# A change to a kernel

A Trainium2 kernel in raw Bass. Each change is traced through the code before it is run; then its result is given, and at the end why.

## The inputs

From the reference program:

~~~python
D_MODEL = 1024
BATCH = 1
SEQ = 512
DEPTH = 2
DEC_BATCH = 8
DEC_SEQ = 1
PAST_LEN = 2048
PAGE_SIZE = 128
N_A_LAYERS = DEPTH // 2
N_B_LAYERS = DEPTH - N_A_LAYERS
D_FF = 2816
HG_HEADS = 8
HG_DK = D_MODEL // HG_HEADS
HG_DV = D_MODEL // HG_HEADS
HG_CHUNK = 64
MLA_HEADS = 8
QK_NOPE = 128
QK_ROPE = 64
V_HEAD = 128
KV_RANK = 256
Q_RANK = 384
ROPE_THETA = 10000.0
Q_BLOCK = 128
EPS = 1e-6
SM_SCALE = (QK_NOPE + QK_ROPE) ** -0.5
kernel_name = 'hgrn2_mla_yoco_macaron_step'
_drawn_inputs = setup_inputs
def setup_inputs(seed: int = 0) -> dict:
    key = jax.random.key(seed)
    ks = iter(jax.random.split(key, 40))
    D = D_MODEL
    n_pages = PAST_LEN // PAGE_SIZE
    n_pool = (DEC_BATCH * n_pages * 5) // 4
    def nrm(shape, scale):
        return scale * jax.random.normal(next(ks), shape, jnp.float32)
    def gain(shape):
        return 1.0 + nrm(shape, 0.02)
    page_table = jax.random.permutation(next(ks), n_pool)[: DEC_BATCH * n_pages]
    page_table = page_table.reshape(DEC_BATCH, n_pages).astype(jnp.int32)
    return {
        'x_prompt': nrm((BATCH, SEQ, D), 1.0),
        'x_sample': nrm((DEC_BATCH, DEC_SEQ, D), 1.0),
        'c_prompt': nrm((BATCH, D), 1.0),
        'c_sample': nrm((DEC_BATCH, D), 1.0),
        'state_hgrn': nrm((N_A_LAYERS, DEC_BATCH, HG_HEADS, HG_DK, HG_DV), 0.5),
        'cache_ckv': nrm((n_pool, PAGE_SIZE, KV_RANK), 1.0),
        'cache_krope': nrm((n_pool, PAGE_SIZE, QK_ROPE), 1.0),
        'page_table': page_table,
        'w_ada': nrm((DEPTH, D, 9 * D), 0.5 * D ** -0.5),
        'b_ada': nrm((DEPTH, 9 * D), 0.02),
        'g_norm': gain((DEPTH, 3, D)),
        'w_ffn_gu': nrm((DEPTH, 2, D, 2 * D_FF), D ** -0.5),
        'w_ffn_down': nrm((DEPTH, 2, D_FF, D), D_FF ** -0.5),
        'hg_w_in': nrm((N_A_LAYERS, D, 4 * D), D ** -0.5),
        'hg_lb': nrm((N_A_LAYERS + 1, D), 0.5),
        'hg_g_out': gain((N_A_LAYERS, D)),
        'hg_w_out': nrm((N_A_LAYERS, D, D), D ** -0.5),
        'kv_w_ada': nrm((D, 2 * D), 0.5 * D ** -0.5),
        'kv_b_ada': nrm((2 * D,), 0.02),
        'kv_g_norm': gain((D,)),
        'kv_w_down': nrm((D, KV_RANK + QK_ROPE), D ** -0.5),
        'kv_g_latent': gain((KV_RANK,)),
        'kv_w_uk': nrm((KV_RANK, MLA_HEADS, QK_NOPE), KV_RANK ** -0.5),
        'kv_w_uv': nrm((KV_RANK, MLA_HEADS, V_HEAD), KV_RANK ** -0.5),
        'q_w_down': nrm((N_B_LAYERS, D, Q_RANK), D ** -0.5),
        'q_g_norm': gain((N_B_LAYERS, Q_RANK)),
        'q_w_up': nrm((N_B_LAYERS, Q_RANK, MLA_HEADS, QK_NOPE + QK_ROPE), Q_RANK ** -0.5),
        'attn_w_out': nrm((N_B_LAYERS, MLA_HEADS * V_HEAD, D), (MLA_HEADS * V_HEAD) ** -0.5),
        'g_final': gain((D,)),
    }
def setup_inputs(seed=0):
    import zlib
    import numpy as np
    out = dict(_drawn_inputs(seed))
    spreads = {}
    factors = {'cache_ckv': 5.157,
     'cache_krope': 8.0,
     'g_norm': 3.114,
     'hg_g_out': 8.0,
     'kv_g_norm': 8.438,
     'kv_g_latent': 8.012,
     'q_g_norm': 8.0,
     'g_final': 2.732,
     'kv_b_ada': 2.759}
    for name, (base, spread) in spreads.items():
        noise = np.random.default_rng([zlib.crc32(name.encode()), seed]).standard_normal(out[name].shape)
        drawn = base * np.exp(spread * noise) if base else spread * noise
        out[name] = __import__('jax').numpy.asarray(drawn.astype(out[name].dtype))
    for name, factor in factors.items():
        out[name] = (out[name] * factor).astype(out[name].dtype)
    return out
~~~

## The kernel

This version passes the check below. Parts that the changes do not touch are left out, as marked.

~~~python
from contextlib import ExitStack, contextmanager
import concourse.bass as bass
from concourse import mybir
F32 = mybir.dt.float32
F32R = mybir.dt.float32r
U32 = mybir.dt.uint32
I32 = mybir.dt.int32
ALU = mybir.AluOpType
ACT = mybir.ActivationFunctionType
AX_X = mybir.AxisListType.X
P = 128
D = 1024
KD = D // P
NP = 512
NS = 8
NT = NP + NS
HT = NT // 2
DFF = 2816
MF = DFF // P
MFA = 12
MFB = MF - MFA
H = 8
KV = 256
RK = KV // P
RQ = 384
QK = RQ // P
ROPE = 64
PAST = 2048
PAGE = 128
NPG = PAST // PAGE
SEQS = 1 + NS
EPS = 1e-6
SM_SCALE = (P + ROPE) ** -0.5
RAW = 4
AHEAD = 2
SLOT = 2048
LAND = 64
ADA_W = 256
ADA_L = 9 * D // ADA_W
C_L0, C_KV, C_L1 = 0, 72, 88
NMOD = 160
V_NORM, V_FINAL, V_KVN, V_LAT, V_Q, V_HG, V_LB = 0, 48, 56, 64, 66, 69, 77
NVEC = 93
NEG = -3.0e38
K_ID, K_ROT, K_CAUS, K_COMB, K_NEW, K_END = 0, 128, 256, 384, 400, 464
ADA_FIRST = 14
ADA_FFN = MF
ADA_TAIL = ADA_L - ADA_FFN - H
def _stream():
    def ffn(with_ada):
        out = []
        for mn in (MFA, MFB):
            out += [SLOT] * (mn * (2 if with_ada else 1)) + [mn // 2 * 256] * 8
        return out
    return ([SLOT] * ADA_FIRST + ffn(True) + [SLOT] * (4 * H + ADA_TAIL + 4) + ffn(True) + [SLOT, KD * P] + ffn(False)
            + [SLOT, KD * P] + [QK * 384, RK * 256, RK * 256] * 4 + [RK * D] + [SLOT] * 4 + ffn(False))
STREAM = _stream()
SLOTS = len(STREAM)
class Tally:
    def __init__(self):
        self.n, self.per, self.i = {}, {}, None
    def add(self, key, by=1):
        self.n[key] = self.n.get(key, 0) + by
    def at(self, key, extra=0, times=1):
        v = self.n.get(key, 0) * times + extra
        if self.i is not None and self.per.get(key, 0):
            return self.i * (self.per[key] * times) + v
        return v
    def words(self, k):
        passes = range(self.count if self.i is not None else 1)
        assert len({STREAM[k + n * self.per.get("split", 0)] for n in passes}) == 1, k
        return STREAM[k]
    @contextmanager
    def loop(self, eng, count, per):
        before = dict(self.n)
        with eng.Fori(0, count) as i:
            self.i, self.per, self.count = i, per, count
            yield i
        self.i = None
        for k in list(self.n):
            step = self.n[k] - before.get(k, 0)
            assert step == per.get(k, 0), (k, step, per.get(k, 0))
            self.n[k] = before.get(k, 0) + count * step
        self.per = {}
def hgrn_events(project):
    t = (lambda a, n: [("tiles", a, n)]) if project else (lambda a, n: [])
    ada = (lambda j: [("ada", j, 0)]) if project else (lambda j: [])
    comb = (lambda j: [("comb", j, 0)]) if project else (lambda j: [])
    g = lambda kind, j=0: [(kind, j, 0)]
    return (g("vt") + t(0, 3) + g("level", 0) + t(3, 3) + g("level", 1) + t(6, 3) + g("level", 2) + t(9, 3)
            + g("level", 3) + t(12, 2) + g("outer", 0) + t(14, 2) + ada(0) + g("level", 4) + t(16, 2) + comb(0)
            + g("level", 5) + t(18, 2) + g("outer", 1) + t(20, 2) + g("level", 6) + t(22, 2) + g("level", 7)
            + t(24, 2) + g("kt") + t(26, 2) + g("state") + t(28, 2) + g("out") + t(30, 2) + ada(1)
            + g("outs") + comb(1))
def last_events():
    events, out, h = hgrn_events(False), [], 0
    for e in events:
        out.append(e)
        if e[0] in ("level", "outer") and h < H - 1:
            out.append(("norm", h, 0))
            h += 1
    return out + [("norm", n, 0) for n in range(h, H + 1)]
def project_events():
    return [("fresh", 0, 16), ("ada", 0, 0), ("tiles", 16, 8), ("comb", 0, 0), ("tiles", 24, 8), ("ada", 1, 0),
            ("comb", 1, 0)]
def build(nc, a, y_prompt, y_sample, st_prompt, st_sample, ckv_prompt, kr_prompt, ckv_sample, kr_sample):
    ctx = ExitStack()
    with ctx:
        at = [(nc.sbuf_base + 63) // 64 * 64]
        def place(name, shape, dt=F32, where=None):
            words = 1
            for s in shape[1:]:
                words *= s
            off = at[0] if where is None else where
            if where is None:
                at[0] += (4 * words + 63) // 64 * 64
            return nc.alloc_sbuf_tensor_at(name, list(shape), dt, offset=off)
        def group(first, *parts):
            out, off = [], first
            for name, shape, dt in parts:
                words = 1
                for s in shape[1:]:
                    words *= s
                out.append(place(name, shape, dt, off))
                off += (4 * words + 63) // 64 * 64
            return out, off
        def sem(name):
            return ctx.enter_context(nc.semaphore(name))
# ... lines 129 to 131 left out
        raw = [place(f"raw{r}", [P, SLOT]) for r in range(RAW)]
        w_lo = [place(f"w_lo{r}", [P, SLOT], F32R, at[0] - 4 * SLOT * (RAW - r)) for r in range(RAW)]
        w_hi = place("w_hi", [P, RAW, SLOT], F32R)
# ... lines 135 to 191 left out
        (qc_hi, qc_lo, qn, qrz, qr, kn, vh, ukt), e8 = group(
            pages_end, ("qc_hi", [P, QK, NT], F32R), ("qc_lo", [P, QK, NT], F32R),
            ("qn", [P, 2, NT], F32), ("qrz", [P, NT], F32), ("qr", [P, 2, NT], F32), ("kn", [P, 2, NP], F32),
            ("vh", [P, 4, 2 * P], F32), ("ukt", [P, 2, RK, P], F32))
# ... lines 196 to 211 left out
        ps = ctx.enter_context(nc.psum_tensor("ps", [P, 8, 512], F32))
        pair = [ps[:, 2 * b:2 * b + 2, 0:HT] for b in range(3)]
        def two(ap):
            return ap.rearrange("p (h n) -> p h n", h=2)
# ... lines 216 to 221 left out
        split_done = sem("lo_half_written")
# ... lines 223 to 245 left out
        gate_read = sem("gate_chunk_read")
        up_read = sem("up_chunk_read")
        hid_done = sem("hidden_chunk_split")
        res_done = sem("residual_chunk_multiplied")
        x_upd = sem("x_chunk_updated")
# ... lines 251 to 324 left out
        def _(sp):
            T = Tally()
            def slot(loads):
                k = T.n.get("slot", 0)
                r = k % RAW
                if k >= RAW:
                    sp.wait_ge(slot_used, T.at("slot", 1 - RAW))
                for dst, src in loads(raw[r][:]):
                    sp.dma_start(dst, src).then_inc(landed[r], LAND // len(loads(raw[r][:])))
                T.add("slot")
            def columns(view, col, width, k0=0, kn=KD):
                h = (kn + 1) // 2
                def loads(w):
                    d = w[:, 0:kn * width].rearrange("p (k n) -> p k n", k=kn)
                    return [(d[:, 0:h, :], view[:, k0:k0 + h, bass.ds(col, width)]),
                            (d[:, h:kn, :], view[:, k0 + h:k0 + kn, bass.ds(col, width)])]
                return slot(loads)
            def gate_up(view, m):
                def loads(w):
                    d = w.rearrange("p (k g n) -> p k g n", k=KD, g=2)
                    return [(d[:, :, g, :], view[:, :, g, bass.ds(m * P, P)]) for g in range(2)]
                return slot(loads)
            def ada_run(view, first, n):
                for j in range(min(4, n)):
                    columns(view, (first + j) * ADA_W, ADA_W)
                full = max(0, n - 4) // 4
                if full:
                    with T.loop(sp, full, {"slot": 4}) as i:
                        for j in range(4):
                            columns(view, i * (4 * ADA_W) + (first + 4 + j) * ADA_W, ADA_W)
                for j in range(4 + 4 * full, n):
                    columns(view, (first + j) * ADA_W, ADA_W)
            def ffn(l, j, ada=None):
                for m0, mn, kn in ((0, MFA, MFA // 2), (MFA, MFB, MFB // 2)):
                    if ada is not None:
                        view, first = ada
                        with T.loop(sp, mn // 2, {"slot": 4}) as i:
                            for q in range(2):
                                gate_up(gu_v[l, j], i * 2 + (m0 + q))
                                columns(view, i * (2 * ADA_W) + (first + m0 + q) * ADA_W, ADA_W)
                    else:
                        with T.loop(sp, mn // 4, {"slot": 4}) as i:
                            for q in range(4):
                                gate_up(gu_v[l, j], i * 4 + (m0 + q))
                        for q in range(mn // 4 * 4, mn):
                            gate_up(gu_v[l, j], m0 + q)
                    with T.loop(sp, 2, {"slot": 4}) as i:
                        for q in range(2):
                            for s in range(2):
                                columns(dn_v[l, j], i * 512 + q * 256, 256, m0 + s * kn, kn)
            def hgrn_project(h):
                def loads(w, g0=0):
                    d = w.rearrange("p (k g n) -> p k g n", k=KD, g=2)
                    return [(d[:, :, g, :], hg_v[:, :, g0 + g, bass.ds(h * P, P)]) for g in range(2)]
                slot(loads)
                columns(kvada_v, h * ADA_W, ADA_W)
                slot(lambda w: loads(w, 2))
                columns(ada_v[1], h * ADA_W, ADA_W)
# ... lines 383 to 401 left out
                def loads(w, hp=hp):
                    d = w[:, 0:QK * 384].rearrange("p (k n) -> p k n", k=QK)
                    out = []
                    for s in range(2):
                        out.append((d[:, :, s * P:(s + 1) * P], qu_v[:, :, 2 * hp + s, 0:P]))
                        out.append((d[:, :, 256 + s * ROPE:256 + (s + 1) * ROPE], qu_v[:, :, 2 * hp + s, P:P + ROPE]))
                    return out
# ... lines 409 to 414 left out
            def pages(seq, q):
                sp.wait_ge(pages_used, T.at("seq", 1))
                for p in range(NPG):
                    v = sp.value_load(pt_sb[0:1, bass.ds(seq * NPG + p, 1)], min_val=0, max_val=top)
                    sp.dma_start(pg[q][:, p, :], ckv_pages[:, bass.ds(v, 1), :].rearrange("p a r -> p (a r)")
                                 ).then_inc(pages_in[q][2 * p // NPG], 16)
                    sp.dma_start(pgk[q][:, p, :], kr_pages[:, bass.ds(v, 1), :].rearrange("p a r -> p (a r)")
                                 ).then_inc(pages_in[q][2 * p // NPG], 16)
                T.add("seq")
# ... lines 424 to 438 left out
        def _(pool):
            T = Tally()
# ... lines 441 to 462 left out
            def head_in(h, q):
                pool.dma_start(ss[:, q, :, :], st_in_v[bass.ds(h, 1)].rearrange("a k b v -> k (a b) v")
                               ).then_inc(ss_in[q], 16)
# ... lines 466 to 508 left out
        def _(pe):
            T = Tally()
            def split():
                pe.wait_ge(split_done, T.at("slot", 1))
            def slabs(kn, width):
                b = T.n.get("slot", 0) % RAW
                return (w_hi[:, b, 0:kn * width].rearrange("p (k n) -> p k n", k=kn),
                        w_lo[b][:, 0:kn * width].rearrange("p (k n) -> p k n", k=kn))
            def tile(out, wh, wl, xh, xl, start, stop):
                for t in range(2):
                    c = slice(t * HT, (t + 1) * HT)
                    pe.matmul(out[:, t, :], wh, xh[:, c], start=start, stop=False)
                    pe.matmul(out[:, t, :], wh, xl[:, c], start=False, stop=False)
                    mm = pe.matmul(out[:, t, :], wl, xh[:, c], start=False, stop=stop)
                return mm
            def chunk(out, hi, lo, col, xh, xl, kn, fresh=False):
                for k in range(kn):
                    if fresh:
                        pe.wait_ge(hn_done, T.at("hn", k + 1))
                    mm = tile(out, hi[:, k, col:col + P], lo[:, k, col:col + P], xh[:, k, :], xl[:, k, :],
                              k == 0, k == kn - 1)
                return mm
            def ada():
                hi, lo = slabs(KD, ADA_W)
                if T.n.get("ada", 0) or T.i is not None:
                    pe.wait_ge(rows_copied, T.at("ada"))
                split()
                for k in range(KD):
                    pe.matmul(ps[0:18, 6, 0:ADA_W], sc18[:, k, :], hi[:, k, :], start=(k == 0), stop=False)
                    mm = pe.matmul(ps[0:18, 6, 0:ADA_W], sc18[:, k, :], lo[:, k, :], start=False, stop=(k == 7))
                mm.then_inc(slot_used, 1)
                T.add("slot")
                T.add("ada")
            def ada_comb():
                pe.wait_ge(rows_copied, T.at("ada"))
                if T.n.get("comb", 0) or T.i is not None:
                    pe.wait_ge(mods_added, T.at("comb"))
                for j in range(2):
                    mm = pe.matmul(ps[:, 7, j * SEQS:(j + 1) * SEQS], rows[:, j * P:(j + 1) * P], comb,
                                   start=True, stop=True)
                mm.then_inc(comb_done, 1)
                T.add("comb")
# ... lines 551 to 558 left out
                            ada()
                            ada_comb()
                for j in range(4 + 4 * full, n):
                    ada()
                    ada_comb()
            def sum_squares(n, out=2):
                for c in range(n):
                    pe.wait_ge(sq_done, T.at("sq", c + 1))
                    for t in range(2):
                        mm = pe.matmul(pair[out][:, t, :], ones[:], sq[:, c % 2, t * HT:(t + 1) * HT],
                                       start=(c == 0), stop=(c == n - 1))
                    mm.then_inc(stats_done, 1)
                T.add("sq", n)
                T.add("root")
            def x_squares():
                pe.wait_ge(xsq_added, T.at("xn", KD, KD))
                for t in range(2):
                    mm = pe.matmul(pair[2][:, t, :], ones[:], rstd[:, t * HT:(t + 1) * HT], start=True, stop=True)
                mm.then_inc(x_stats, 1)
                T.add("xn")
            def fresh_pair(hi, lo):
                for k in range(KD):
                    pe.wait_ge(hn_done, T.at("hn", k + 1))
                    ends = []
                    for m in range(2):
                        c = slice(m * P, (m + 1) * P)
                        ends.append(tile(pair[m], hi[:, k, c], lo[:, k, c], hn_hi[:, k, :], hn_lo[:, k, :], k == 0,
                                         k == KD - 1))
                T.add("hn", KD)
                return ends
            def hidden(fresh=False, combine=False):
                hi, lo = slabs(KD, 2 * P)
                split()
                pe.wait_ge(gate_read, T.at("up", 1))
                if fresh:
                    pe.wait_ge(up_read, T.at("up", 1))
                    gate_end, up_end = fresh_pair(hi, lo)
                    gate_end.then_inc(gate_done, 1)
                    up_end.then_inc(slot_used, 1)
                    T.add("up")
                    T.add("slot")
                    return
                chunk(pair[0], hi, lo, 0, hn_hi, hn_lo, KD).then_inc(gate_done, 1)
                if combine:
                    ada_comb()
                pe.wait_ge(up_read, T.at("up", 1))
                chunk(pair[1], hi, lo, P, hn_hi, hn_lo, KD).then_inc(slot_used, 1)
                T.add("up")
                T.add("slot")
            def down(kn):
                with T.loop(pe, 2, {"slot": 4, "res": 4}):
                    for q in range(2):
                        for s in range(2):
                            hi, lo = slabs(kn, 256)
                            split()
                            for m in range(2):
                                if s == 0:
                                    pe.wait_ge(x_upd, T.at("res", m + 1))
                                for k in range(kn):
                                    c = slice(m * P, (m + 1) * P)
                                    mm = tile(pair[m], hi[:, k, c], lo[:, k, c], hid_hi[:, s * kn + k, :],
                                              hid_lo[:, s * kn + k, :], s == 0 and k == 0, s == 1 and k == kn - 1)
                                if s == 1 and m == 0:
                                    mm.then_inc(res_done, 1)
                            mm.then_inc(slot_used, 1)
                            T.add("slot")
                        T.add("res", 2)
            def ffn(with_ada):
                for half, mn in ((0, MFA), (1, MFB)):
                    pe.wait_ge(x_upd, T.at("res", 2))
                    by_hand = 2 if with_ada else mn % 4 or 4
                    for m in range(by_hand):
                        hidden(half == 0 and m == 0, with_ada and (half or m))
                        if with_ada:
                            ada()
                    if with_ada:
                        with T.loop(pe, (mn - 2) // 2, {"slot": 4, "up": 2, "ada": 2, "comb": 2}):
                            for q in range(2):
                                hidden(False, True)
                                ada()
                    else:
                        with T.loop(pe, (mn - by_hand) // 4, {"slot": 4, "up": 4}):
                            for q in range(4):
                                hidden()
                    T.add("hid", mn)
                    pe.wait_ge(hid_done, T.at("hid"))
                    down(mn // 2)
                if with_ada:
                    ada_comb()
            def out_projection(fresh):
                for s in range(4):
                    hi, lo = slabs(KD, 256)
                    split()
                    if fresh and s == 0:
                        pe.wait_ge(x_upd, T.at("res", 2))
                        ends = fresh_pair(hi, lo)
                    for m in range(2):
                        if fresh and s == 0:
                            mm = ends[m]
                        else:
                            pe.wait_ge(x_upd, T.at("res", m + 1))
                            mm = chunk(pair[m], hi, lo, m * P, hn_hi, hn_lo, KD)
                        mm.then_inc(slot_used if m else res_done, 1)
                    T.add("slot")
                    T.add("res", 2)
            def hgrn_step(events, q, first):
                def att():
                    b = T.n.get("att", 0) % 2
                    pe.wait_ge(att_read[b], T.at(f"att{b}", 1))
                    T.add("att")
                    T.add(f"att{b}")
                    return ps[:, 4 + b, :], att_done[b]
                for kind, j, n in events:
                    if kind == "fresh":
                        split()
                        i_end, f_end = fresh_pair(*slabs(KD, 2 * P))
                        i_end.then_inc(proj_mid, 1)
                        f_end.then_inc(slot_used, 1)
                        T.add("slot")
                    elif kind == "tiles":
                        for idx in range(j, j + n):
                            c, k = divmod(idx, KD)
                            hi, lo = slabs(KD, 2 * P)
                            if k == 0:
                                if c == 0:
                                    split()
                                    if not first:
                                        pe.wait_ge(i_read, T.at("proj"))
                                elif c == 1:
                                    if not first:
                                        pe.wait_ge(g_read, T.at("proj"))
                                elif c == 2:
                                    split()
                                    pe.wait_ge(q_read, T.at("proj", 1))
                                else:
# ... lines 694 to 717 left out
                    elif kind == "level":
# ... lines 719 to 721 left out
                        for c in range(4):
                            s = slice(c * P, (c + 1) * P)
                            mm = pe.matmul(out[:, s], kk[:, q, s], qs[:, q, s], start=True, stop=True)
                        mm.then_inc(done, 1)
# ... lines 726 to 745 left out
                    elif kind == "out":
                        out, done = att()
                        for c in range(4):
                            s = slice(c * P, (c + 1) * P)
                            if c == 1:
                                pe.wait_ge(st_done, T.at("head", 1))
# ... lines 752 to 951 left out
            def turn(g, q):
                b = 4 * (g % 2)
                pe.wait_ge(ct_copied_a, T.at("ct", g + 1))
                pe.wait_ge(ct_copied_d, T.at("ct", g + 1))
                for p in range(4):
                    for r in range(RK):
                        pe.transpose(ps[:, b + r, p * P:(p + 1) * P], pg[q][:, 4 * g + p, r * P:(r + 1) * P], ident)
                    mm = pe.transpose(ps[0:ROPE, b + 2, p * P:(p + 1) * P], pgk[q][:, 4 * g + p, :], ident)
                mm.then_inc(ct_t, 1)
            def scores(g, q):
                pe.wait_ge(ct_copied_a, T.at("ct", g + 3))
                pe.wait_ge(ct_copied_d, T.at("ct", g + 3))
                if g >= 2:
                    pe.wait_ge(sc_copied, T.at("ct", g - 1))
                o = ps[0:H, 3 + 4 * (g % 2), :]
                for r in range(RK):
                    pe.matmul(o, qsamp[:, q, r, :], cts[g % 2][:, r, :], start=(r == 0), stop=False)
                pe.matmul(o, qsamp[0:ROPE, q, 2, :], cts[g % 2][0:ROPE, 2, :], start=False, stop=True
                          ).then_inc(sc_mul, 1)
            def first_turns(q):
                pe.wait_ge(pages_in[q][0], T.at(f"seq{q}", 16 * NPG, 16 * NPG))
                T.add(f"seq{q}")
                turn(0, q)
                turn(1, q)
# ... lines 976 to 1045 left out
        def _(act):
            T = Tally()
            def split_hi():
                k = T.n.get("split", 0)
                if k == SLOTS:
                    return
                r = k % RAW
                turns = LAND * (k // RAW + 1)
                if T.i is not None:
                    turns = T.i * (LAND * T.per["split"] // RAW) + turns
                act.wait_ge(landed[r], turns)
                n = T.words(k)
                act.activation(w_hi[:, r, 0:n], raw[r][:, 0:n], ACT.Copy).then_inc(hi_done, 1)
                T.add("split")
            def ada():
                split_hi()
                act.wait_ge(slot_used, T.at("slot", 1))
                if T.n.get("ada", 0):
                    act.wait_ge(comb_done, T.at("ada"))
                act.activation(rows[:], ps[0:2 * SEQS, 6, 0:ADA_W], ACT.Copy).then_inc(rows_copied, 1)
                T.add("slot")
                T.add("ada")
            def ada_run(n):
                for j in range(min(4, n)):
                    ada()
                full = max(0, n - 4) // 4
                if full:
                    with T.loop(act, full, {"slot": 4, "split": 4, "ada": 4}):
                        for j in range(4):
                            ada()
                for j in range(4 + 4 * full, n):
                    ada()
            def squares(n, source):
                for c in range(n):
                    src = source(c)
                    if T.n.get("sq", 0) + c >= 2:
                        act.wait_ge(stats_done, T.at("sq", c - 1))
                    act.activation(sq[:, c % 2, :], src, ACT.Square).then_inc(sq_done, 1)
                T.add("sq", n)
            def take_root(n, out=2):
                act.wait_ge(stats_done, T.at("sq"))
                act.activation(two(root[:]), pair[out], ACT.Sqrt, scale=1.0 / (n * P), bias=eps[:, 0:1]
                               ).then_inc(root_done, 1)
            def x_square(c, wait=None):
                if wait is not None:
                    act.wait_ge(*wait)
                if T.n.get("xn", 0) or c >= 2:
                    act.wait_ge(xsq_added, T.at("xn", c - 1, KD))
                act.activation(sq[:, c % 2, :], x[:, c, :], ACT.Square).then_inc(xsq_done, 1)
            def updated(c):
                return x_upd, T.at("res", 3 + c)
            def x_root_of():
                act.wait_ge(x_stats, T.at("xn", 1))
                act.activation(two(root[:]), pair[2], ACT.Sqrt, scale=1.0 / D, bias=eps[:, 0:1]).then_inc(x_root, 1)
                T.add("xn")
            def norm(base, fresh=True):
                if fresh:
                    x_root_of()
                for c in range(KD):
                    act.wait_ge(tn_done, T.at("hn", c + 1))
                    if c >= 2:
                        act.wait_ge(hn_done, T.at("hnd", c - 1))
                    mod = dict(scale=amod[:, c, 0:1], bias=mods[:, base + c, 0:1])
                    act.activation(tt[:, c % 2, 0:NP], tn[:, c % 2, 0:NP], ACT.Identity, **mod)
                    act.activation(hn_hi[:, c, 0:NP], tn[:, c % 2, 0:NP], ACT.Identity, **mod).then_inc(aff_done, 1)
                T.add("hn", KD)
                T.add("hnd", KD)
            def hidden():
                split_hi()
                act.wait_ge(gate_done, T.at("up", 1))
                if T.n.get("up", 0) >= 2:
                    act.wait_ge(up_read, T.at("up"))
                act.activation(two(sg[:, T.n.get("up", 0) % 2, :]), pair[0], ACT.Silu).then_inc(gate_read, 1)
                T.add("up")
                T.add("slot")
            def ffn(with_ada):
                for half, mn in ((0, MFA), (1, MFB)):
                    by_hand = 2 if with_ada else mn
                    for m in range(by_hand):
                        hidden()
                        if with_ada:
                            ada()
                    if with_ada:
                        with T.loop(act, (mn - 4) // 2, {"slot": 4, "split": 4, "up": 2, "ada": 2}):
                            for q in range(2):
                                hidden()
                                ada()
                        for m in range(2):
                            hidden()
                            ada()
                    for c in range(KD):
                        split_hi()
                        T.add("slot")
                        if half and c % 2:
                            x_square(c - 1, updated(c - 1))
                            x_square(c, updated(c))
                    T.add("res", KD)
            def out_projection():
                for c in range(0, KD, 2):
                    split_hi()
                    T.add("slot")
                    x_square(c, updated(c))
                    x_square(c + 1, updated(c + 1))
                T.add("res", KD)
            def hgrn_step(events, q, h):
                def att():
                    b = T.n.get("att", 0) % 2
                    T.add("att")
                    T.add(f"att{b}")
                    return ps[:, 4 + b, :], att_done[b], T.at(f"att{b}"), att_read[b]
# ... lines 1156 to 1302 left out
            def att():
                b = T.n.get("att", 0) % 2
                T.add("att")
                T.add(f"att{b}")
                return ps[:, 4 + b, :], att_done[b], T.at(f"att{b}"), att_read[b]
            for hp in range(4):
# ... lines 1309 to 1321 left out
                act.wait_ge(q_done, 4 * hp + 4)
                act.activation(kn[:], ps[:, 0:2, :], ACT.Copy).then_inc(q_copied, 1)
                src, done, count, read = att()
                act.wait_ge(done, count)
# ... lines 1326 to 1351 left out
            def copy_pages(g):
                b = 4 * (g % 2)
                act.wait_ge(ct_t, T.at("ct", g + 1))
                act.activation(cts[g % 2][:, 0:2, :], ps[:, b:b + 2, :], ACT.Copy).then_inc(ct_copied_a, 1)
            def copy_scores(g):
                act.wait_ge(sc_mul, T.at("ct", g + 1))
                act.activation(srow[:, g * 512:(g + 1) * 512], ps[0:H, 3 + 4 * (g % 2), :], ACT.Copy
                               ).then_inc(sc_copied, 1)
# ... lines 1360 to 1374 left out
                if more:
                    copy_pages(0)
                    copy_pages(1)
            copy_pages(0)
            copy_pages(1)
            with T.loop(act, NS // 2 - 1, per):
                sequence(True)
                sequence(True)
            sequence(True)
            sequence(False)
            T.add("slot")
            out_projection()
            norm(C_L1 + 48)
            ffn(False)
            x_root_of()
            for w in range(10):
                t, half = divmod(w, 2)
                act.wait_ge(y_t, w + 1)
                if t in (2, 3) and half == 0:
                    act.wait_ge(y_out[t % 2], 16)
                n = P if t < 4 else NS
                dst = ynat[:, t % 2, half * 512:(half + 1) * 512] if t < 4 else yns[:, half * 512:(half + 1) * 512]
                act.activation(dst, ps[0:n, 4 + w % 4, :], ACT.Copy).then_inc(y_copied, 1)
        @block.vector
        def _(dve):
            T = Tally()
            def link(ins):
                ins.then_inc(chain, 1)
                T.add("chain")
                dve.wait_ge(chain, T.at("chain"))
            def split_lo():
                k = T.n.get("split", 0)
                if k == SLOTS:
                    return
                r = k % RAW
                dve.wait_ge(hi_done, T.at("split", 1))
                n = T.words(k)
                dve.tensor_tensor(w_lo[r][:, 0:n], raw[r][:, 0:n], w_hi[:, r, 0:n], ALU.subtract).then_inc(split_done, 1)
                T.add("split")
            def add_mods(col):
                dve.wait_ge(comb_done, T.at("comb", 1))
                dve.tensor_tensor(mods[:, bass.ds(col, 2), :], ps[:, 7, 0:2 * SEQS].rearrange("p (c s) -> p c s", c=2),
                                  bias[:, bass.ds(col, 2)].unsqueeze(2).broadcast_to([P, 2, SEQS]), ALU.add
                                  ).then_inc(mods_added, 1)
                T.add("comb")
            def ada(col):
                split_lo()
                T.add("slot")
                add_mods(col)
            def ada_run(first, n):
                for j in range(min(4, n)):
                    ada(2 * (first + j))
                full = max(0, n - 4) // 4
                if full:
                    with T.loop(dve, full, {"slot": 4, "split": 4, "comb": 4}) as i:
                        for j in range(4):
                            ada(i * 8 + 2 * (first + 4 + j))
                for j in range(4 + 4 * full, n):
                    ada(2 * (first + j))
            def split_act(src, hi, lo, done=None):
                link(dve.tensor_copy(hi, src))
                ins = dve.tensor_tensor(lo, src, hi, ALU.subtract)
                if done is not None:
                    ins.then_inc(done, 1)
            def add_square(c):
                dve.wait_ge(xsq_done, T.at("xn", c + 1, KD))
                if c == 0:
                    return
                if c >= 2:
                    dve.wait_ge(xsq_added, T.at("xn", c, KD))
                first = sq[:, 0, :] if c == 1 else rstd[:]
                dve.tensor_tensor(rstd[:], first, sq[:, c % 2, :], ALU.add).then_inc(xsq_added, 2 if c == 1 else 1)
            def norm(base, gain, gate_base, factor, fresh=True):
                dve.wait_ge(mods_added, T.at("comb"))
                dve.scalar_tensor_tensor(amod[:], mods[:, base + KD:base + 2 * KD, :], 1.0,
                                         vec[:, gain:gain + KD].unsqueeze(2).broadcast_to([P, KD, SEQS]), ALU.add, ALU.mult)
                if gate_base is not None:
                    if T.n.get("res", 0):
                        dve.wait_ge(x_upd, T.at("res", 2, 2))
                    dve.tensor_scalar(gate[:], mods[:, gate_base:gate_base + KD, :].rearrange("p c s -> p (c s)"),
                                      factor, None, ALU.mult)
                if fresh:
                    add_square(KD - 1)
                    T.add("xn")
                    dve.wait_ge(x_root, T.at("xn"))
                    link(dve.reciprocal(rstd[:], root[:]))
                for c in range(KD + 1):
# ... lines 1462 to 1471 left out
                    else:
                        dve.wait_ge(aff_done, T.at("hn", c))
                        dve.tensor_tensor(hn_lo[:, c - 1, 0:NP], tt[:, (c - 1) % 2, 0:NP], hn_hi[:, c - 1, 0:NP],
                                          ALU.subtract).then_inc(hn_done, 1)
                T.add("hn", KD)
            def hidden(m, col=None):
                split_lo()
                if col is not None:
                    add_mods(col)
                dve.wait_ge(slot_used, T.at("slot", 1))
                dve.wait_ge(gate_read, T.at("up", 2))
                if T.n.get("up", 0):
                    dve.wait_ge(hid_done, T.at("up"))
                dve.tensor_tensor(two(hf[:]), pair[1], two(sg[:, T.n.get("up", 0) % 2, :]), ALU.mult).then_inc(up_read, 1)
                dve.wait_ge(up_read, T.at("up", 2))
                split_act(hf[:].unsqueeze(1), hid_hi[:, bass.ds(m, 1), :], hid_lo[:, bass.ds(m, 1), :], hid_done)
                T.add("up")
                T.add("slot")
            def residual(c, m):
                if m == 0:
                    dve.wait_ge(res_done, T.at("res", 1))
                else:
                    dve.wait_ge(slot_used, T.at("slot", 1))
# ... lines 1495 to 1501 left out
                dve.tensor_tensor(xc[:, :, NP:NT], xc[:, :, NP:NT], t9[:, m, 0:NS].unsqueeze(1), ALU.add
                                  ).then_inc(x_upd, 1)
            def down(squares):
                for c in range(0, KD, 2):
                    split_lo()
                    T.add("slot")
                    split_lo()
                    for m in range(2):
                        residual(c + m, m)
                        if squares and c + m >= 2:
                            add_square(c + m - 1)
                    T.add("slot")
                    T.add("res")
            def ffn(col=None):
                done = 0
                def with_ada(m):
                    hidden(m, col + 2 * (done - 1) if done else None)
                    split_lo()
                    T.add("slot")
                for half, mn in ((0, MFA), (1, MFB)):
                    if col is None:
                        for m in range(mn):
                            hidden(m)
                    else:
                        for m in range(2):
                            with_ada(m)
                            done += 1
                        with T.loop(dve, (mn - 4) // 2, {"slot": 4, "split": 4, "up": 2, "comb": 2, "chain": 2}) as i:
                            for q in range(2):
                                hidden(i * 2 + (2 + q), i * 4 + (col + 2 * (done - 1 + q)))
                                split_lo()
                                T.add("slot")
                        done += mn - 4
                        for m in range(mn - 2, mn):
                            with_ada(m)
                            done += 1
                    down(half == 1)
                if col is not None:
                    add_mods(col + 2 * (done - 1))
            def out_projection():
                for s in range(4):
                    split_lo()
                    for m in range(2):
                        residual(2 * s + m, m)
                        if 2 * s + m >= 2:
                            add_square(2 * s + m - 1)
                    T.add("slot")
                    T.add("res")
            def hgrn_step(events, q, h, hnext, ada_cols):
                def att():
                    b = T.n.get("att", 0) % 2
                    T.add("att")
                    T.add(f"att{b}")
                    return ps[:, 4 + b, :], att_done[b], T.at(f"att{b}"), att_read[b]
                for kind, j, n in events:
                    if kind in ("tiles", "fresh"):
                        if j % 16 == 0:
                            split_lo()
                        for c in range(4):
                            if not j < 8 * (c + 1) <= j + n:
                                continue
                            if c == 0:
                                dve.wait_ge(act_part, T.at("proj", 1, 2))
                                dve.tensor_tensor(two(qs[:, 1 - q, :]), pair[0], two(sgq[:]), ALU.mult).then_inc(q_read, 1)
                            elif c == 1:
                                dve.wait_ge(f_read, T.at("proj", 1))
                                lb, ub = low[:, 0, bass.ds(hnext, 1)], low[:, 1, bass.ds(hnext, 1)]
                                dve.tensor_scalar(fg[:, 1 - q, :], s1[:], ub, lb, ALU.mult, ALU.add)
                                dve.tensor_scalar(kk[:, 1 - q, :], s2[:], ub, None, ALU.mult).then_inc(fk_done, 1)
                                T.add("slot")
                            elif c == 3:
                                dve.wait_ge(act_part, T.at("proj", 2, 2))
                                dve.tensor_tensor(gg[:, bass.ds(hnext, 1), :].rearrange("p a (h n) -> p (a h) n", h=2),
                                                  pair[1], two(sgg[:]), ALU.mult).then_inc(g_read, 1)
                                T.add("slot")
                                T.add("proj")
                    elif kind == "norm":
                        hgrn_norm(j)
                    elif kind == "ada":
                        split_lo()
                        T.add("slot")
                    elif kind == "comb":
                        add_mods(ada_cols[j])
                    elif kind == "level":
                        src, done, count, read = att()
                        dve.wait_ge(done, count)
                        qh, kh, fh = qs[:, q, 0:NP], kk[:, q, 0:NP], fg[:, q, 0:NP]
                        if j == 0:
                            link(dve.memset(attn[:], 0.0))
# ... lines 1591 to 1607 left out
                    elif kind == "state":
# ... lines 1609 to 1612 left out
                        for c in range(1, 4):
                            ins = dve.scalar_tensor_tensor(st[:, c, :], st[:, c - 1, :], tot[:, NP - 8 + c:NP - 7 + c],
                                                           src[:, c * P:(c + 1) * P], ALU.mult, ALU.add)
                            if c < 3:
                                link(ins)
                        ins.then_inc(st_done, 1)
                        dve.wait_ge(st_done, T.at("head", 1))
                        dve.sem_inc(read, 1)
                    elif kind == "outer":
# ... lines 1622 to 1626 left out
                        for b in range(4):
                            t = 4 * j + b
                            ins = dve.scalar_tensor_tensor(ss[:, q, t, :], ss[:, q, t, :], fg[:, q, NP + t:NP + t + 1],
                                                           kvo[:, b, :], ALU.mult, ALU.add)
                        ins.then_inc(ss_done, 1)
                    elif kind in ("vt", "kt", "out", "outs"):
                        att()
# ... lines 1634 to 1636 left out
            def hgrn_norm(h):
                if h < ADA_TAIL:
                    split_lo()
                    T.add("slot")
                if h >= 1:
# ... lines 1642 to 1652 left out
            def small_norm(chunks, n, gain, hi, lo):
                dve.wait_ge(root_done, T.at("root", 1))
                T.add("root")
                link(dve.reciprocal(tn[:, 1, :], root[:]))
                for c in range(n):
                    link(dve.scalar_tensor_tensor(chunks[:, c, :], chunks[:, c, :], vec[:, gain + c:gain + c + 1],
                                                  tn[:, 1, :], ALU.mult, ALU.mult))
                    split_act(chunks[:, c, :], hi[:, c, :], lo[:, c, :])
            dve.sem_inc(up_read, 1)
            dve.sem_inc(x_upd, 2)
            dve.sem_inc(ss_done, 1)
            dve.sem_inc(ct_copied_d, 2)
# ... lines 1665 to 1673 left out
            link(dve.tensor_copy(sc18[:, :, 0:SEQS], scv))
            dve.tensor_tensor(sc18[:, :, SEQS:], scv, sc18[:, :, 0:SEQS], ALU.subtract).then_inc(sc_done, 1)
            dve.wait_ge(start_c, 2)
            dve.tensor_tensor(low[:, 0, :], vec[:, V_LB:V_LB + H], vec[:, V_LB + H:V_LB + 2 * H], ALU.subtract
# ... lines 1678 to 1733 left out
            def att():
                b = T.n.get("att", 0) % 2
                T.add("att")
                T.add(f"att{b}")
                return ps[:, 4 + b, :], att_done[b], T.at(f"att{b}"), att_read[b]
            for hp in range(4):
# ... lines 1740 to 1747 left out
                for s in range(2):
                    rp = slice(s * ROPE, (s + 1) * ROPE)
                    ins = dve.tensor_tensor(qr[rp, s, :], qr[rp, s, :], tn_m[rp, :], ALU.add)
                ins.then_inc(rope_done, 1)
                split_lo()
                T.add("slot")
# ... lines 1754 to 1792 left out
            def copy_rope(g):
                dve.wait_ge(ct_t, T.at("ct", g + 1))
                dve.tensor_copy(cts[g % 2][0:ROPE, 2, :], ps[0:ROPE, 4 * (g % 2) + 2, :]).then_inc(ct_copied_d, 1)
            def queries(seq, q):
                for r in range(RK):
                    dve.tensor_copy(qsamp[:, q, r, :].unsqueeze(1), ql[:, r, bass.ds(seq, 1), :])
                dve.tensor_copy(qsamp[0:ROPE, q, RK, :].unsqueeze(1), qrs[:, bass.ds(seq, 1), :]).then_inc(qs_ready, 1)
# ... lines 1800 to 1834 left out
            link(dve.tensor_copy(hn_hi[:, :, NP:NT], heads))
            dve.tensor_tensor(hn_lo[:, :, NP:NT], heads, hn_hi[:, :, NP:NT], ALU.subtract).then_inc(os_split, 1)
            out_projection()
            norm(C_L1 + 48, V_NORM + 40, C_L1 + 64, 0.5)
# ... lines 1839 to 1845 left out
_INS = ["x_prompt", "x_sample", "c_prompt", "c_sample", "state_hgrn", "cache_ckv", "cache_krope", "page_table", "w_ada",
# ... lines 1847 to 1849 left out
_OUTS = [(1, NP, D), (NS, 1, D), (1, 1, H, P, P), (1, NS, H, P, P), (1, NP, KV), (1, NP, ROPE), (NS, 1, KV),
         (NS, 1, ROPE)]
def _tables():
# ... lines 1853 to 1855 left out
    half = ROPE // 2
# ... lines 1857 to 1872 left out
    ang = (pos[None, :] * np.tile(freq, 4)[:, None]).astype(np.float32)
    rotary = np.stack([np.cos(ang), np.sin(ang)], axis=1).astype(np.float32)
    return {"consts": c, "level_masks": masks, "rotary": rotary}
def kernel(**inputs):
# ... lines 1877 to 1884 left out
    for name, a in given.items():
        arrays[f"in_{name}"] = a
        aps[name] = nc.dram_tensor(f"in_{name}", a.shape, _mybir.dt.from_np(a.dtype), kind="ExternalInput").ap()
    outs = [nc.dram_tensor(f"out_{i}", s, _mybir.dt.float32, kind="ExternalOutput").ap() for i, s in enumerate(_OUTS)]
# ... lines 1889 to 1892 left out
~~~

## The check

Each version is built for the chip and then run in the instruction-level simulator with its race detector on. The run must end, and the outputs must be finite and agree with the reference within bounds. A version can fail by a data race, a semaphore race, a deadlock, NaN or inf, wrong values, a read of memory that it has not written, or a refusal by the build. The simulator fills memory that was never written with NaN and refuses most reads of bytes that still belong to an earlier tile.

## Change 1, to the kernel above

~~~diff
--- before.py
+++ after.py
@@ -586,11 +586,14 @@
                                          k == KD - 1))
                 T.add("hn", KD)
                 return ends
-            def hidden(fresh=False, combine=False):
+            def hidden(fresh=False, combine=False, first=False):
                 hi, lo = slabs(KD, 2 * P)
                 split()
                 pe.wait_ge(gate_read, T.at("up", 1))
+                if first:
+                    pe.wait_ge(x_upd, T.at("res", 1))
                 if fresh:
+                    pe.wait_ge(x_upd, T.at("res", 2))
                     pe.wait_ge(up_read, T.at("up", 1))
                     gate_end, up_end = fresh_pair(hi, lo)
                     gate_end.then_inc(gate_done, 1)
@@ -602,6 +605,8 @@
                 if combine:
                     ada_comb()
                 pe.wait_ge(up_read, T.at("up", 1))
+                if first:
+                    pe.wait_ge(x_upd, T.at("res", 2))
                 chunk(pair[1], hi, lo, P, hn_hi, hn_lo, KD).then_inc(slot_used, 1)
                 T.add("up")
                 T.add("slot")
@@ -611,6 +616,8 @@
                         for s in range(2):
                             hi, lo = slabs(kn, 256)
                             split()
+                            if q == 0:
+                                pe.wait_ge(hid_done, T.n["hid"] - (0 if s else kn))
                             for m in range(2):
                                 if s == 0:
                                     pe.wait_ge(x_upd, T.at("res", m + 1))
@@ -625,10 +632,9 @@
                         T.add("res", 2)
             def ffn(with_ada):
                 for half, mn in ((0, MFA), (1, MFB)):
-                    pe.wait_ge(x_upd, T.at("res", 2))
                     by_hand = 2 if with_ada else mn % 4 or 4
                     for m in range(by_hand):
-                        hidden(half == 0 and m == 0, with_ada and (half or m))
+                        hidden(half == 0 and m == 0, with_ada and (half or m), m == 0)
                         if with_ada:
                             ada()
                     if with_ada:
@@ -641,7 +647,6 @@
                             for q in range(4):
                                 hidden()
                     T.add("hid", mn)
-                    pe.wait_ge(hid_done, T.at("hid"))
                     down(mn // 2)
                 if with_ada:
                     ada_comb()
@@ -1402,15 +1407,18 @@
                 ins.then_inc(chain, 1)
                 T.add("chain")
                 dve.wait_ge(chain, T.at("chain"))
-            def split_lo():
+            def split_lo(part=None):
                 k = T.n.get("split", 0)
                 if k == SLOTS:
                     return
                 r = k % RAW
                 dve.wait_ge(hi_done, T.at("split", 1))
                 n = T.words(k)
-                dve.tensor_tensor(w_lo[r][:, 0:n], raw[r][:, 0:n], w_hi[:, r, 0:n], ALU.subtract).then_inc(split_done, 1)
-                T.add("split")
+                c = {None: slice(0, n), 0: slice(0, n // 2), 1: slice(n // 2, n)}[part]
+                ins = dve.tensor_tensor(w_lo[r][:, c], raw[r][:, c], w_hi[:, r, c], ALU.subtract)
+                if part != 0:
+                    ins.then_inc(split_done, 1)
+                    T.add("split")
             def add_mods(col):
                 dve.wait_ge(comb_done, T.at("comb", 1))
                 dve.tensor_tensor(mods[:, bass.ds(col, 2), :], ps[:, 7, 0:2 * SEQS].rearrange("p (c s) -> p c s", c=2),
@@ -1555,8 +1563,10 @@
                     return ps[:, 4 + b, :], att_done[b], T.at(f"att{b}"), att_read[b]
                 for kind, j, n in events:
                     if kind in ("tiles", "fresh"):
-                        if j % 16 == 0:
+                        if j == 16 or kind == "fresh":
                             split_lo()
+                        elif j in (6, 9):
+                            split_lo(j // 9)
                         for c in range(4):
                             if not j < 8 * (c + 1) <= j + n:
                                 continue
~~~

### Trace

1. Hunks in order.
   - `hidden` on PE gains `first`. It waits for `x_upd` at `res+1` before the gate chunk (`pair[0]`, banks 0-1) and at `res+2` before the up chunk (`pair[1]`, banks 2-3). The fresh path waits for `res+2`.
   - `down` gains a `hid_done` wait when `q == 0`: `hid - kn` for s=0 and `hid` for s=1.
   - `ffn` loses `x_upd` at `res+2` before each half and passes `m == 0` as `first`.
   - `ffn` loses `pe.wait_ge(hid_done, T.at("hid"))` before `down`.
   - `split_lo` on DVE takes `part`: halves of `w_lo[r]`, with `split_done` raised only on None or part 1.
   - `hgrn_step` on DVE moves the split of `j == 0` to parts at j=6 and j=9. Splits at j=16 and at "fresh" remain.

2. Can the gate chunk overwrite residual data? `dve.sem_inc(x_upd, 2)` seeds the count, and each `residual` adds 1. After `res` earlier residuals the final value is `res+2`, so `res+1` means that only the last one (m=1, which reads `pair[1]`) may be outstanding. The gate chunk writes `pair[0]` only. The up chunk waits for `res+2`. In the fresh path both pairs wait for `res+2` before `fresh_pair`. All `x_upd` increments come from DVE in one sequence. This hunk is ordered.

3. Are the new `hid_done` numbers right? For half 0, mn=12 and kn=6, with `T.add("hid", mn)` already executed. In the first ffn hid=12: s=0 waits for 6 and reads `hid_hi` 0..5; s=1 waits for 12 and reads 6..11. For half 1, mn=10 and kn=5: hid=22, so the waits are 17 and 22, and s=0 reads 0..4. `T.n["hid"]` does not change inside the loop; the second trip repeats a wait that is already met. The hidden operands themselves are covered.

4. What else did the removed wait order? DVE's `hidden` raises `hid_done` after its multiply has read `pair[1]`, and that multiply follows `dve.wait_ge(gate_read, T.at("up", 2))`. So `hid_done >= 12` also said that ACT had finished the last Silu out of `pair[0]` and DVE the last multiply out of `pair[1]`. `down` begins with `tile(pair[m], ...)`, with start at k=0, into those same banks. Does another wait still say this?

5. The candidates for s=0, m=0 of the first `down` after hidden 11 are `split()`, `hid_done >= 6`, and `x_upd` at `res+1`.
   - `hid_done >= 6` speaks of hidden 5.
   - `x_upd` is at its seed of 2 with `res` 0, so the waits for 1 and 2 are met from the start.
   - `up_read`: PE's own up chunk 11 waited for `T.at("up", 1)` = 12. With the seed of 1 that covers multiplies 0..10, not 11.
   - `ada()` between them waits for `rows_copied` of the preceding ada, which ACT issued before Silu 11.

   That leaves `split()`.

6. Does `split_done` for the down slot come after multiply 11? If splitting ran level with the slots, DVE would split the down slot in `down`, after hidden 11, and the answer would be yes. The code shows a lead: `AHEAD = 2`, and both split helpers have `if k == SLOTS: return`, which would be needless with no lead. The loops agree. ACT and DVE use `(mn - 4) // 2` trips, leaving two hidden/ada pairs by hand, while PE runs `(mn - 2) // 2`. With a lead of two, four trips starting at local slot 4 split local slots 6..21. A fifth would split 22..25, where 24 and 25 are down slots of 1536 words, and `words` would assert. The priming itself is in a left-out place.

7. Call the first down slot d. In the with-ada ffn, hidden 11 is slot d-2 and ada 11 is d-1. DVE's first line in `hidden(11)` is `split_lo()`, which splits slot d before the waits on `slot_used` and `gate_read` and before the multiply. ACT's `split_hi()` likewise precedes Silu 11. So `split_done` for d can be reached while Silu 11 and multiply 11 are both pending. The answer to step 6 is no. In `ffn(False)` it is earlier still: slot d is split in hidden 10.

8. Follow the machine. PE ends gate chunk 11 and raises `gate_done`. It runs up chunk 11 and raises `slot_used`, runs ada 11, then starts `down` with a write to `pair[0]`. ACT may still be reading `pair[0]` in Silu 11: no chain runs from `gate_read` of hidden 11 to that matmul. After the m=0 chunk, PE writes `pair[1]`; DVE reads `pair[1]` only after the `slot_used` of up chunk 11, and no wait joins its `up_read` to the matmul. The s=1 wait for `hid` comes after both s=0 writes. The Trainium skill's PSUM page says the hardware does not arbitrate a TensorE write against a ScalarE or VectorE access of one bank and quadrant, and asks for a semaphore guard by bank. Here the addresses coincide too. That is an unordered write after read, although in time the long up chunk and ada may hide the first pair.

9. Half 1 has the same gap. Hidden 9 is its last, s=0 waits for 17, which names hidden 4 of that half, and `x_upd` names residuals of the earlier `down`. Later trips of the down loop are protected: their s=0 matmuls wait for residuals, which follow the hidden work on DVE.

10. Does the moved hgrn split starve PE? With the lead of two, the split formerly at j=0 serves the slot whose `split()` PE performs at c == 2, idx 16. Parts at j=6 and j=9 precede that in DVE's event order, and j=9 comes before `outer` 0. Level events between them need PE work at idx below 12 only. No cycle appears.

11. Are the halves sound? For 2048 words the slices are 0..1023 and 1024..2047. `w_lo[r]` lies on `raw[r]`, so part 0 overwrites only raw words that part 1 does not read. Both parts wait for the same `hi_done`, and `k` advances at part 1 only. Project events use "fresh", 16 and 24, and split at the first two as before. Part 0 carries no increment of its own; DVE queues are FIFO, and level work with `link` waits sits between the parts. The lines inside `level` are partly left out, but nothing printed makes this a stronger fault.

12. Weighing: the `x_upd` rearrangement, the hidden counts and the split halves hold. The removed `hid_done` wait was also the guard for the last gate and up reads, and the split that could replace it is issued two slots early. The missing order exists on every schedule, from the first ffn on. The forecast is a data race in PSUM banks 0-3 between the first `down` matmuls and the last hidden chunk's Silu or multiply.

Verdict before the run: it fails with a data race (chance of passing: 7 in 100).

### Result

The version failed with a data race.

~~~text
PsumBankConflict: PSUM bank conflict (core 0): PE WRITE(ps) and the earlier Activation READ(ps) both use PSUM bank 0, partitions 0-31, and nothing orders them: the earlier instruction is Activation instruction #107 and engine PE is only synchronized with Activation instructions through #106.
Prior Instruction I-15328 : ACT Activation wait:S[up_chunk_read]>=11 out=[dt.float32@sg_100_set+520:[[1040, 128], [1, 520]]] in=[dt.float32@ps_set:[[4096, 128], [512, 2], [1, 260]], 0, 1, 0] func=ActivationFunctionType.Silu  update:S[gate_chunk_read]++1
Current Instruction I-3993 :  PE Matmult wait:S[x_chunk_updated]>=R[PE_tmp_3990] out=[dt.float32@ps_set:[[4096, 128], [1, 260]]] in=[dt.float32r@hid_hi_98_set:[[6240, 128], [1, 260]], dt.float32r@w_hi_60_set+4096:[[8192, 128], [1, 128]]] start_tensor_calc=True stop_tensor_calc=False tile_size=(128, 128) tile_position=(0, 0) 
~~~

## Trying a fix

Steps 4 to 8 found this fault. Activation #107, the Silu that waits for `up_chunk_read` >= 11 (hidden 11), reads bank 0; the PE Matmult I-3993 is the first `down` write there. Its `x_chunk_updated` wait and the early `hid_done` count name neither that Silu nor the last multiply.

~~~diff
--- before.py
+++ after.py
@@ -621,4 +621,5 @@
                             for m in range(2):
                                 if s == 0:
+                                    pe.wait_ge(up_read if m else gate_read, T.at("up", 1))
                                     pe.wait_ge(x_upd, T.at("res", m + 1))
                                 for k in range(kn):
~~~

After n hidden chunks both counts end at n + 1, the seed included, so `T.at("up", 1)` names the last Silu before `pair[0]` is written and the last multiply before `pair[1]` is. Both halves are covered, and the loop has no "up" step, so the number stays fixed. Neither wait needs work from `down`, so no cycle arises. The early `hid_done` waits stay. The remaining risk is a second fault in the moved splits or the `x_upd` waits, which look ordered. Chance of passing: 88 in 100.

The patched version passed the check.

The run confirms that the two waits order the first `down` writes after the last Silu and the last multiply; the patched version was not run on a chip. The patch cures the fault. It gives up the overlap of those writes with the last reads and keeps the early `hid_done` counts. Repeats for `q == 1` and the second trip are already met. The `x_upd` moves and split halves passed with the rest, not alone.

## Why change 1 failed

The deciding rule is in the Trainium skill's PSUM page: guard PSUM by bank and quadrant with semaphores, because the hardware does not arbitrate. Before the change the full `hid_done` count did this for both pairs, through DVE's `gate_read` wait and multiply. A chip is exposed to `PSUM_COLLISION` or overwritten gate values; whether the intervening up chunk and ada hide it there is not run.

The trace in hindsight. The forecast was right. Step 7 decided it: `split_lo()` and `split_hi()` for the first `down` slot precede multiply 11 and Silu 11, so `split()` orders neither. Step 4 named what the removed wait had covered, and step 5 eliminated the other waits.

The numbers hold when recounted: waits 6 and 12, then 17 and 22; local splits 6..21; 1536 words. The `link` waits that step 11 puts between the two parts are not printed: level 2 lies between j=6 and j=9, and the one `link` printed under `level` stands under `if j == 0`.

The lead of two in steps 6, 7 and 10 was inferred, since the priming is left out. It fits the message: `split_hi()` stands just before Silu 11 and is likely #106. The seed of `gate_read` is left out too; PE's first wait for 1 and DVE's first wait for 2 imply it.

The patched version keeps the `x_upd` moves, the partial `hid_done` waits and the halved split, which supports steps 2, 3, 10 and 11. The `pair[1]` race of step 8 is not named by the message; the patched version guards it as well.

To carry over. When a wait on finished results is split so that a consumer can start earlier, list which PSUM reads the old wait also closed. Check that the consumer's first write to those banks still follows the last read, especially where weight splitting runs slots ahead.
